# A change to a kernel

A Trainium2 kernel in raw Bass. Each change is traced through the code before it is run; then its result is given, and at the end why.

## The inputs

From the reference program:

~~~python
D_MODEL = 1024
BATCH = 1
SEQ = 256
DEPTH = 2
CHUNK = 64
Q_BLOCK = 128
P_DIM = 256
MLA_HEADS = 8
MLA_NOPE = 64
MLA_ROPE = 32
MLA_V = 64
Q_LORA = 256
KV_LORA = 256
ROPE_BASE = 10000.0
SB_HEADS = 8
SB_DIM = 64
FOX_HEADS = 16
FOX_DIM = 64
D_FF = ((-(-8 * D_MODEL // 3)) + 255) // 256 * 256
DEEPNORM_ALPHA = (2.0 * DEPTH) ** 0.25
DEEPNORM_BETA = (8.0 * DEPTH) ** -0.25
N_EVEN = (DEPTH + 1) // 2
N_ODD = DEPTH // 2
IN_A = Q_LORA + KV_LORA + MLA_ROPE
IN_B = 3 * SB_HEADS * SB_DIM
IN_C = 3 * FOX_HEADS * FOX_DIM + FOX_HEADS
MIX_A = MLA_HEADS * MLA_V + SB_HEADS * SB_DIM
MIX_C = FOX_HEADS * FOX_DIM
DEPTH_2 = 1
D_MIX = D_MODEL
RET_HEADS = 4
RET_DK = 128
RET_DV = 128
RET_CHUNK = 128
NSA_HEADS = 8
NSA_KV_GROUPS = 2
NSA_HPG = NSA_HEADS // NSA_KV_GROUPS
NSA_DH = 64
CMP_LEN = 32
CMP_STRIDE = 16
CMP_HID = 256
SEL_BLOCK = 64
SEL_TOPN = 16
WINDOW = 512
FORCED_SCORE = 1e9
ROPE_THETA = 10000.0
PEER_HEADS = 8
PEER_NKEYS = 128
PEER_TOPK = 16
PEER_DQ = 256
def setup_inputs(seed=0):
    out = dict(first_inputs(seed))
    for name, value in second_inputs(seed + 1).items():
        if name != "x":
            out[name + "_2"] = value
    return out
def setup_inputs(seed=0):
    import zlib
    import numpy as np
    out = dict(_drawn_inputs(seed))
    spreads = {}
    factors = {'a_q_norm': 8.0,
     'a_kv_norm': 8.0,
     'ple_b_gate': 8.0,
     'b_ada_2': 3.448,
     'g_norm_mix_2': 8.0,
     'pe_cmp_k_2': 8.0,
     'pe_cmp_v_2': 8.0,
     'w_cmp_k1_2': 3.569,
     'b_cmp_k1_2': 8.0,
     'w_cmp_k2_2': 3.546,
     'b_cmp_v1_2': 40.966,
     'g_norm_ffn_2': 7.647,
     'g_norm_final_2': 7.789}
    for name, (base, spread) in spreads.items():
        noise = np.random.default_rng([zlib.crc32(name.encode()), seed]).standard_normal(out[name].shape)
        drawn = base * np.exp(spread * noise) if base else spread * noise
        out[name] = __import__('jax').numpy.asarray(drawn.astype(out[name].dtype))
    for name, factor in factors.items():
        out[name] = (out[name] * factor).astype(out[name].dtype)
    return out
~~~

## The kernel

This version passes the check below. Parts that the changes do not touch are left out, as marked.

~~~python
from contextlib import ExitStack
import numpy as np
import concourse.bass as bass
from concourse import mybir
F32 = mybir.dt.float32
F32R = mybir.dt.float32r
U32 = mybir.dt.uint32
ALU = mybir.AluOpType
ACT = mybir.ActivationFunctionType
AX = mybir.AxisListType
ENG = mybir.EngineType
P = 128
S = 256
NT = S // P
D = 1024
KD = D // P
HALF = 512
F = 2816
KF = F // P
ALPHA = 4.0 ** 0.25
# ... lines 21 to 26 left out
RH, RDK = 4, 128
NCB = (S - 32) // 16 + 1
CMPH = 256
NE = 128
PH = 8
TOPK = 16
LEAD = 32
RING = 3
AHEAD = 3
BODY = 2 * RING
# ... lines 37 to 39 left out
KEEP = {}
# ... lines 41 to 57 left out
class Lane:
    def __init__(self, nc, engine, name):
        self.e, self.sem, self.n, self.seen = engine, nc.alloc_semaphore(f"{name}_done"), 0, {}
    def did(self, instruction):
        instruction.then_inc(self.sem, 1)
        self.n += 1
        return (self.sem, self.n)
    def wait(self, *results):
        for r in results:
            if r is None:
                continue
            sem, value = r
            if self.seen.get(id(sem), 0) < value:
                self.e.wait_ge(sem, value)
                self.seen[id(sem)] = value
def build(nc, a, out, dbg=None):
# ... lines 74 to 76 left out
    T, C, V, G = pe.e, act.e, dve.e, pool.e
# ... lines 78 to 84 left out
    def sb(stack, name, shape, dt=F32):
        return stack.enter_context(nc.sbuf_tensor(name, shape, dt))
    def load(engine, dst, src, name):
        sem = nc.alloc_semaphore(f"ld_{name}")
        engine.dma_start(dst, src).then_inc(sem, 16)
        return (sem, 16)
    bank = [base.enter_context(nc.psum_tensor(f"bank{i}", [P, HALF], F32))[:, :] for i in range(8)]
# ... lines 92 to 99 left out
    mod = sb(base, "mod", [P, 6 * KD])
    ga2 = sb(base, "ga2", [P, D])
    gains = sb(base, "gains", [P, 2 * KD])
    nhalf = sb(base, "nhalf", [P, 4])
    ident = keep[:, slice(*KEEP["ident"])]
    iota = keep[:, slice(*KEEP["iota"])]
    ones = keep[:, slice(*KEEP["ones"])]
    def vcol(name, k=0, n=1):
        return vec[:, VEC[name][0] + k:VEC[name][0] + k + n]
    stream = a["stream"]
    pieces = stream.shape[0]
    landed = [nc.alloc_semaphore(f"piece_landed{i}") for i in range(RING)]
    s_high = nc.alloc_semaphore("piece_high")
    s_low = nc.alloc_semaphore("piece_low")
    s_used = nc.alloc_semaphore("piece_used")
    def load_piece(slot, q):
        src = stream[bass.ds(q, 1)].rearrange("a p n -> (a p) n")
        sp.dma_start(ring[slot][:, :], src).then_inc(landed[slot], 16)
# ... lines 118 to 129 left out
    def split(q, i=None, low=V):
        s, rounds = (0, 0) if i is None else (i * BODY, i * (BODY // RING))
# ... lines 132 to 135 left out
        C.activation(wh[q % AHEAD][:, :], ring[slot][:, :], ACT.Copy).then_inc(s_high, 1)
        low.wait_ge(s_high, s + (q + 1))
        low.tensor_tensor(wl[q % AHEAD][:, :], ring[slot][:, :], wh[q % AHEAD][:, :],
                          ALU.subtract).then_inc(s_low, 1)
    def piece_ops(q, s, products):
        T.wait_ge(s_low, s + (q + 1))
        products(wh[q % AHEAD], wl[q % AHEAD]).then_inc(s_used, 1)
    def step(products, low=V):
        q = pos["q"]
        piece_ops(q, 0, products)
        if q + AHEAD < pieces:
            split(q + AHEAD, low=low)
        pos["q"] = q + 1
        ada_step()
        return (s_used, q + 1)
    def mm3(o, left, right, start, stop):
        T.matmul(o, left[0], right[0], start=start, stop=False, skip_group_check=True)
        T.matmul(o, left[0], right[1], start=False, stop=False, skip_group_check=True)
        return T.matmul(o, left[1], right[0], start=False, stop=stop, skip_group_check=True)
    operand = {"ready": []}
# ... lines 156 to 162 stand in the diff
                for kk in range(min(per, nk - k0)):
# ... lines 164 to 169 stand in the diff
                                   (h[:, kk * width:(kk + 1) * width], l[:, kk * width:(kk + 1) * width]),
                                   k == 0, k == nk - 1)
                return last
            done = step(products)
        return done
    def feature_piece(dst, low=V):
        def products(h, l):
            for k in range(KD):
                need_x(k)
                last = mm3(dst, (h[:, k * P:(k + 1) * P], l[:, k * P:(k + 1) * P]),
                           (xh[:, k, :], xl[:, k, :]), k == 0, k == KD - 1)
            return last
        return step(products, low)
    ada = {"next": None, "turn": 0, "every": 2}
    def ada_step():
        n = ada["next"]
        ada["turn"] += 1
        if n is None or n > 6 * KD or not ada["every"] or ada["turn"] % ada["every"]:
            return
        if n < 6 * KD:
            act.wait(ada["done"][n - 2] if n >= 2 else None)
            C.dma_start(ada["tile"][n % 2][:, :], a["w_ada"][n]).then_inc(ada["sem"][n % 2], 16)
        if n >= 1:
            m = n - 1
            t = ada["tile"][m % 2]
            dve.wait((ada["sem"][m % 2], 16 * (m // 2 + 1)), ada["cond"])
            ada["done"].append(dve.did(V.tensor_tensor_reduce(
                out=t[:, :], in0=t[:, :], in1=ada["silu_c"][:, :], scale=1.0, scalar=0.0,
                op0=ALU.mult, op1=ALU.add, accum_out=mod[:, m:m + 1])))
        ada["next"] = n + 1
    def turn(src, dst_banks, ready):
        out = []
        for j in range(KD // 2):
            pe.wait(*ready[j])
            for kk in range(2):
                for t in range(NT):
                    k = 2 * j + kk
                    last = T.transpose(dst_banks[j][:, kk * S + t * P:kk * S + (t + 1) * P],
                                       src[:, t, k * P:(k + 1) * P], ident)
            out.append(pe.did(last))
        return out
    def split_banks(banks, turned, gain=None, bias=None, tmp=None):
        operand["ready"] = []
        highs = []
        for j in range(len(banks) + 1):
            if j < len(banks):
                if gain is None:
                    act.wait(turned[j])
                    src = banks[j][:, :].rearrange("p (a t) -> p a t", a=2)
                else:
# ... lines 220 to 223 left out
                    g = act.did(C.activation(tmp[:, k + 1, :], banks[j][:, S:2 * S], ACT.Identity, bias=bias(k + 1),
                                             scale=gain(k + 1)))
                    act.wait(g)
                    src = tmp[:, k:k + 2, :]
                highs.append((act.did(C.activation(xh[:, 2 * j:2 * j + 2, :], src, ACT.Copy)), src))
            if j > 0:
                i = j - 1
                hi, src = highs[i]
                dve.wait(hi)
                operand["ready"].append(dve.did(V.tensor_tensor(xl[:, 2 * i:2 * i + 2, :], src, xh[:, 2 * i:2 * i + 2, :],
                                                                ALU.subtract)))
# ... lines 235 to 242 left out
    def residual_and_stats(z, st, g, y, scale, banks):
        dve.wait(y)
        gs = slice(g * HALF, (g + 1) * HALF)
        for t in range(NT):
            m = dve.did(V.scalar_tensor_tensor(z[:, t, gs], x[:, t, gs], scale, banks[t][:, :], ALU.mult, ALU.add))
        dve.wait(m)
        for t in range(NT):
            s = dve.did(V.bn_stats(st[:, t, g, :], z[:, t, gs]))
        return s
# ... lines 252 to 278 left out
    def rope(dst, src, cos, sin, h, d, scope_tiles, ready, free=None):
# ... lines 280 to 286 left out
        dve.wait(*ready, free)
# ... lines 288 to 304 left out
    def deliver(j, b, done):
        src = b[:, :].rearrange("p (a t) -> p a t", a=2)
        act.wait(done)
        hi = act.did(C.activation(xh[:, 2 * j:2 * j + 2, :], src, ACT.Copy))
        dve.wait(hi)
        operand["ready"][j] = dve.did(V.tensor_tensor(xl[:, 2 * j:2 * j + 2, :], src, xh[:, 2 * j:2 * j + 2, :],
                                                      ALU.subtract))
    def softmax_heads(units, mask, scale, base, ready, before=(), own_banks=True):
        n = name("sm")
        scope = ExitStack()
# ... lines 315 to 318 left out
        sums = sb(scope, f"{n}_sum", [P, len(units), NT])
        rec = sb(scope, f"{n}_rec", [P, len(units), NT])
        masked, expd, normed, turned, moved, valued = {}, {}, {}, {}, {}, {}
        pe.wait(*ready)
        act.wait(*before)
        for st in range(len(units) + 4):
            ada_step()
            u = st
            if u < len(units):
# ... lines 328 to 347 left out
                expd[u] = act.did(C.activation(pr[u % 4][:, P:384], sc[u % 3][:, P:384], ACT.Exp,
                                               bias=nm[:, u, 1:2], accum_out=sums[:, u, 1:2]))
# ... lines 350 to 378 left out
            if 0 <= u < len(units):
# ... lines 380 to 382 left out
                if h % 4 == 0 and first and h >= 8:
                    pe.wait(operand["ready"][base // 2 + h // 4 - 2])
# ... lines 385 to 389 left out
    def pair_turn(dst, src, ready, banks, scale=1.0):
        done = {}
        for j in range(len(src) // 2):
            b = banks[j % len(banks)]
            pe.wait(*ready, done.get(j - len(banks)))
# ... lines 395 to 401 left out
            done[j] = act.did(C.activation(dst[0:rows, 2 * j:2 * j + 2, :],
                                           b[0:rows, :].rearrange("p (a t) -> p a t", a=2), ACT.Copy,
                                           scale=scale))
# ... lines 405 to 413 left out
    ada["sem"] = [nc.alloc_semaphore(f"ada_landed{i}") for i in range(2)]
# ... lines 415 to 424 left out
        operand["ready"].append(dve.did(V.tensor_tensor(xl[:, js, :], xt_f[:, js, :], xh[:, js, :], ALU.subtract)))
# ... lines 426 to 429 left out
    def load_behind(used, dst, src, nm_):
        G.wait_ge(s_used, used)
# ... lines 432 to 435 left out
    def debug(nm_, ap, ready):
        if dbg is not None and nm_ in dbg:
            sem = nc.alloc_semaphore(f"dbg_{nm_}")
            pool.wait(*ready)
            G.dma_start(dbg[nm_], ap).then_inc(sem, 16)
            for lane in lanes:
                lane.wait((sem, 16))
    def mixer_a():
        scope = ExitStack()
# ... lines 445 to 450 left out
        outer2, scope = scope, ExitStack()
# ... lines 452 to 487 left out
        for dst, b in ((sbq, bank[4:6]), (sbk, bank[6:8]), (sbv, bank[4:6])):
# ... lines 489 to 494 left out
            if dst is sbq:
# ... lines 496 to 505 left out
                for k in range(4):
                    dve.wait(turned[k // 2])
                    g = dve.did(V.tensor_scalar(cT[:, k, :], bank[k // 2][:, (k % 2) * S:(k % 2 + 1) * S],
                                                vcol("qkv_norm", k), None, ALU.mult))
                act.wait(g)
                h = act.did(C.activation(ch[:, :, :], cT[:, :, :], ACT.Copy))
                dve.wait(h)
                lo = dve.did(V.tensor_tensor(cl[:, :, :], cT[:, :, :], ch[:, :, :], ALU.subtract))
# ... lines 514 to 523 left out
        for t in range(NT):
            kc = pool.did(G.tensor_copy(ka[:, t, :, NOPE:QKD], kr_t[:, t:t + 1, :].broadcast_to([P, NH, ROPE])))
        pe.wait(lo)
        y = project((ch[:, 0:2, :], cl[:, 0:2, :]), 2, bank[0:2])
        act.wait(y)
        for t in range(NT):
            qn = act.did(C.activation(qa[:, t, :, 0:NOPE], bank[t][:, :].rearrange("p (h d) -> p h d", h=NH), ACT.Copy))
        pe.wait(sb_done)
        y = project((ch[:, 0:2, :], cl[:, 0:2, :]), 2, [bank[4][:, 0:256], bank[5][:, 0:256]], 256)
# ... lines 533 to 536 left out
        y = project((ch[:, 2:4, :], cl[:, 2:4, :]), 2, bank[6:8])
        act.wait(y)
        for t in range(NT):
            kn = act.did(C.activation(ka[:, t, :, 0:NOPE], bank[6 + t][:, :].rearrange("p (h d) -> p h d", h=NH), ACT.Copy))
        pe.wait(qn)
        y = project((ch[:, 2:4, :], cl[:, 2:4, :]), 2, bank[0:2])
        act.wait(y)
        for t in range(NT):
            vn = act.did(C.activation(va[:, t, :], bank[t][:, :], ACT.Copy))
        barrier()
        q1 = pair_turn(qT, [lambda t, h=h: qa[:, t, h, :] for h in range(NH)], [], bank[0:2])
        k1 = pair_turn(kT, [lambda t, h=h: ka[:, t, h, :] for h in range(NH)], [], bank[2:4])
        q2 = pair_turn(sqT, [lambda t, m=m: sbq[:, t, m * P:(m + 1) * P] for m in range(4)], [], bank[4:6], DH ** -0.5)
        k2 = pair_turn(skT, [lambda t, m=m: sbk[:, t, m * P:(m + 1) * P] for m in range(4)], [], bank[6:8])
        barrier()
# ... lines 552 to 558 stand in the diff
        softmax_heads([(h, qT[0:QKD, h, :], kT[0:QKD, h, :], [va[:, s, h * DH:(h + 1) * DH] for s in range(2)],
                        None, None, True, True) for h in range(NH)], cst("chunked"), QKD ** -0.5, 0, [q1, k1])
        az = sb(scope, "sb_a", [P, NH, 384])
        lz = sb(scope, "sb_l", [P, NH, 384])
        wz = [sb(scope, f"sb_w{i}", [P, 384]) for i in range(2)]
        spz, cum, left, valued, ex, ln = {}, {}, {}, {}, {}, {}
        pe.wait((act.sem, act.n), (dve.sem, dve.n), (pool.sem, pool.n))
        for h in range(NH):
            b = bank[h]
            rs = slice((h % 2) * DH, (h % 2) * DH + DH)
# ... lines 569 to 573 left out
            ab = act.did(C.activation(az[:, h, :], b[:, 0:384], ACT.Abs))
            act.wait(ab)
            ex[h] = act.did(C.activation(lz[:, h, :], az[:, h, :], ACT.Exp, scale=-1.0))
        for h0 in range(0, NH, 2):
            act.wait(ex[h0 + 1])
            ln[h0] = ln[h0 + 1] = act.did(C.activation(lz[:, h0:h0 + 2, :], lz[:, h0:h0 + 2, :], ACT.Ln, bias=1.0))
        for st in range(NH + 1):
            h = st
            if h < NH:
                dve.wait(ln[h])
                s1 = dve.did(V.scalar_tensor_tensor(az[:, h, :], bank[h][:, 0:384], 0.0, lz[:, h, :], ALU.max, ALU.add))
# ... lines 585 to 591 left out
            h = st - 1
            if h >= 0:
                dve.wait(cum[h])
                left[h] = dve.did(V.scalar_tensor_tensor(az[:, h, :], bank[h][:, 0:384], 0.0, cst("past_add"),
                                                         ALU.min, ALU.add))
                act.wait(left[h], valued.get(h - 2))
# ... lines 598 to 607 left out
        scope = ExitStack()
# ... lines 609 to 657 left out
    def ffn(z, st, scope, layer, before):
        hh = sb(scope, f"h_high{layer}", [P, KF, S], F32R)
        hl = sb(scope, f"h_low{layer}", [P, KF, S], F32R)
        sg = [sb(scope, f"silu{layer}_{i}", [P, S]) for i in range(3)]
        hf = [sb(scope, f"h_full{layer}_{i}", [P, S]) for i in range(3)]
        s_silu = nc.alloc_semaphore(f"silu_done{layer}")
        s_gate = nc.alloc_semaphore(f"gate_steps{layer}")
        q0 = pos["q"]
        def tile(u, i):
            n3 = 0 if i is None else i * 3
            s = 0 if i is None else i * BODY
            q = q0 + 2 * u
            ga, gb = bank[u % 3], bank[3 + u % 3]
            for piece, g in ((0, ga), (1, gb)):
                if piece == 0:
                    if i is not None or u >= 3:
                        T.wait_ge(s_gate, 3 * n3 + 3 * (u - 3) + 1 if i is not None else 3 * (u - 3) + 1)
                def products(h, l, g=g):
                    for k in range(KD):
                        if i is None:
                            need_x(k)
                        last = mm3(g[:, 0:S], (h[:, k * P:(k + 1) * P], l[:, k * P:(k + 1) * P]),
                                   (xh[:, k, :], xl[:, k, :]), k == 0, k == KD - 1)
                    return last
                piece_ops(q + piece, s, products)
                split(q + piece + AHEAD, i)
                if piece == 0:
                    C.wait_ge(s_used, s + (q + 1))
                    if i is not None or u >= 3:
                        C.wait_ge(s_gate, 3 * n3 + 3 * (u - 3) + 1)
# ... lines 688 to 694 left out
            V.tensor_tensor(hf[u % 3][:, :], sg[u % 3][:, :], gb[:, 0:S], ALU.mult).then_inc(s_gate, 1)
            V.wait_ge(s_gate, 3 * n3 + (3 * u + 1))
            row = u if i is None else bass.ds(n3 + u, 1)
            hrow = hh[:, row, :] if i is None else hh[:, row, :].rearrange("p a t -> p (a t)")
            lrow = hl[:, row, :] if i is None else hl[:, row, :].rearrange("p a t -> p (a t)")
            V.tensor_copy(hrow, hf[u % 3][:, :]).then_inc(s_gate, 1)
            V.wait_ge(s_gate, 3 * n3 + (3 * u + 2))
            V.tensor_tensor(lrow, hf[u % 3][:, :], hrow, ALU.subtract).then_inc(s_gate, 1)
        for u in range(3):
            tile(u, None)
        with nc.Fori(1, KF // 3, engines=(ENG.PE, ENG.Activation, ENG.DVE)) as i:
            for u in range(3):
                tile(u, i)
        for u in range(3 * (KF // 3), KF):
# ... lines 709 to 726 stand in the diff
        pll = sb(scope, f"p_l{layer}", [P, 2, S], F32R)
        pool.wait((dve.sem, dve.n), (act.sem, act.n), (pe.sem, pe.n))
        return pf, phh, pll, load(G, pf[:, :, :], a["p_fm"][layer], f"p{layer}")
    def ple(scope, layer, last_layer, loaded, x_done):
        pf, phh, pll, ld = loaded
        u = sb(scope, f"ple_u{layer}", [P, NT, D])
        act.wait(ld)
        h = act.did(C.activation(phh[:, :, :], pf[:, :, :], ACT.Copy))
        dve.wait(h)
        p_ready = dve.did(V.tensor_tensor(pll[:, :, :], pf[:, :, :], phh[:, :, :], ALU.subtract))
        sig = {}
        for g in range(2):
            y = project((xh, xl), KD, bank[2 * g:2 * g + 2])
            gs = slice(g * HALF, (g + 1) * HALF)
            for t in range(NT):
                dve.wait(y)
                b = dve.did(V.tensor_tensor(u[:, t, gs], bank[2 * g + t][:, :], rows[:, 4, gs], ALU.add))
                act.wait(b)
                sig[t, g] = act.did(C.activation(u[:, t, gs], u[:, t, gs], ACT.Sigmoid))
        pe.wait(p_ready)
        done = []
        for g in range(2):
            y = project((phh, pll), 2, bank[4 + 2 * g:6 + 2 * g])
            gs = slice(g * HALF, (g + 1) * HALF)
            for t in range(NT):
                dve.wait(y, sig[t, g], x_done)
                m = dve.did(V.tensor_tensor(u[:, t, gs], u[:, t, gs], bank[4 + 2 * g + t][:, :], ALU.mult))
                dve.wait(m)
                done.append(dve.did(V.tensor_tensor(x[:, t, gs], x[:, t, gs], u[:, t, gs], ALU.add)))
        if not last_layer:
            turned = turn(x, bank[0:4], [done[0:2], done[0:2], done[2:4], done[2:4]])
            done = [split_banks(bank[0:4], turned)]
        return done
    ada["next"] = None
    for layer, mixer in ((0, mixer_a), (1, mixer_c)):
        if layer == 1:
            pool.wait((dve.sem, dve.n))
            later["rows"] = load(G, rows[:, :, :], a["rows1"].unsqueeze(0).broadcast_to([P, 5, D]), "rows1")
        if layer == 1:
            ada["every"] = 2
        scope = ExitStack()
        mixer()
        ada["every"] = 0 if layer == 0 else 2
        z = sb(scope, f"z_mix{layer}", [P, NT, D])
        st = sb(scope, f"stats_mix{layer}", [P, NT, 2, 6])
        dve.wait(ld_x)
        for g in range(2):
            y = project((xh, xl), KD, bank[2 * g:2 * g + 2])
            sd = residual_and_stats(z, st, g, y, ALPHA, bank[2 * g:2 * g + 2])
        pool.wait(later["rows"])
        dve.wait(later["rows"])
        lo, xd = layer_norm_into_x(z, st, sd, f"ln1_g{layer}", f"ln1_b{layer}", (rows[:, 0, :], rows[:, 1, :]), scope)
        debug(f"ln1_{layer}", x[:, :, :], [xd])
        scope.close()
        ada["every"] = 2
        scope = ExitStack()
        z = sb(scope, f"z{layer}", [P, NT, D])
        st = sb(scope, f"stats{layer}", [P, NT, 2, 6])
        ple_operand = ple_load(scope, layer)
# ... lines 786 to 806 stand in the diff
        sq = sb(scope, f"{n}_sq", [P, NT, D])
        ss = sb(scope, f"{n}_ss", [P, NT])
        sv = sb(scope, f"{n}_sv", [P, NT])
        rr = sb(scope, f"{n}_rr", [P, NT])
        tmp = sb(scope, f"{n}_tmp", [P, KD, S])
# ... lines 812 to 814 left out
        s2 = dve.did(V.tensor_tensor_reduce(out=sq[:, 1, :], in0=x[:, 1, :], in1=x[:, 1, :], scale=1.0, scalar=0.0,
                                            op0=ALU.mult, op1=ALU.add, accum_out=ss[:, 1:2]))
        dve.wait(s, s2)
        e = dve.did(V.tensor_scalar(sv[:, :], ss[:, :], 1.0 / D, 1e-6, ALU.mult, ALU.add))
# ... lines 819 to 821 left out
        normed = [act.did(C.activation(sq[:, 0, :], x[:, 0, :], ACT.Copy, scale=rr[:, 0:1])),
# ... lines 823 to 825 left out
        return split_banks(banks, turned, lambda k: gains[:, which * KD + k:which * KD + k + 1],
                           lambda k: mod[:, shift + k:shift + k + 1], tmp)
    def row_of(row, dg, col):
        for k in range(KD):
            d_ = dve.did(V.tensor_scalar(dg[:, k, :], ident, mod[:, col + k:col + k + 1], None, ALU.mult))
        pe.wait(d_, (act.sem, act.n))
        for g in range(2):
            last = T.matmul(bank[6 + g][:, :], ones, dg[:, 4 * g:4 * g + 4, :].rearrange("p k n -> p (k n)"),
                            start=True, stop=True)
        b = pe.did(last)
        act.wait(b)
        for g in range(2):
            c = act.did(C.activation(row[:, g * HALF:(g + 1) * HALF], bank[6 + g][:, :], ACT.Copy))
        return row, c
    scope = ExitStack()
    rms_operand(scope, 0, [(dve.sem, dve.n)], bank[4:8])
    release()
    scope.close()
# ... lines 844 to 850 stand in the diff
    rk = sb(inner, "rk", [P, NT, HALF])
    rv = sb(inner, "rv", [P, NT, HALF])
    rg = sb(inner, "rg", [P, NT, HALF])
    nq = sb(inner, "nq", [P, NT, HALF])
    kdup = {n: sb(inner, f"kdup_{n}", [P, NT, 2, 2, DH]) for n in ("kc", "vc", "ks", "kw")}
# ... lines 856 to 862 left out
    freed = {}
    rotated = {}
    rd = None
    for n, (dst, kind) in enumerate(((rq, "r"), (rk, "r"), (rv, None), (rg, "silu"), (nq, "n"))):
        b = bank[2 * (n % 3):2 * (n % 3) + 2]
# ... lines 868 to 874 stand in the diff
                rd, freed[n] = rope(dst[:, t, :].rearrange("p (h d) -> p h d", h=h),
                                    b[t][:, :].rearrange("p (h d) -> p h d", h=h),
                                    tab(f"cos_{kind}", t, d), tab(f"sin_{kind}", t, d), h, d, rtab, [y], rd)
                rotated[n] = rd
            else:
                act.wait(y)
                freed[n] = act.did(C.activation(dst[:, t, :], b[t][:, :], ACT.Silu if kind else ACT.Copy))
    b = bank[4:6]
    pe.wait(freed[2])
    y = project((xh, xl), KD, b)
    for t in range(NT):
# ... lines 886 to 889 left out
        for dup in range(2):
            C.activation(kdup["vc"][:, t, :, dup, :], b[t][:, 256:384].rearrange("p (g d) -> p g d", g=2), ACT.Copy)
        vdone = act.did(C.activation(nvs[:, t, :], b[t][:, 384:512], ACT.Copy))
    b = [bank[0][:, 0:256], bank[1][:, 0:256]]
    pe.wait(freed[3])
    y = project((xh, xl), KD, b, 256)
    for t in range(NT):
# ... lines 897 to 899 left out
        act.wait(freed[6])
        vdone = act.did(C.activation(nvw[:, t, :], b[t][:, 128:256], ACT.Copy))
    pool.wait(rd)
    for i, n in enumerate(("kc", "ks", "kw")):
        for t in range(NT):
# ... lines 905 to 911 stand in the diff
    rqT = sb(inner, "rqT", [P, RH, S])
    rkT = sb(inner, "rkT", [P, RH, S])
    nqT = sb(inner, "nqT", [P, NH // 2, S])
    kT = {n: sb(inner, f"kT_{n}", [P, 2, S]) for n in kdup}
    pt1 = pair_turn(rqT, [lambda t, m=m: rq[:, t, m * P:(m + 1) * P] for m in range(4)], [rotated[0], freed[4]], bank[2:4])
    pt2 = pair_turn(rkT, [lambda t, m=m: rk[:, t, m * P:(m + 1) * P] for m in range(4)], [rotated[1], vdone], bank[4:6])
# ... lines 918 to 920 left out
        last = T.transpose(bank[7][:, t * 32:t * 32 + 3 * NH], gt_f[:, t * P:(t + 1) * P], ident[0:3 * NH, 0:3 * NH])
    td = pe.did(last)
    act.wait(td)
    for t in range(NT):
        gd = act.did(C.activation(gt[:, t, :].rearrange("p (b h) -> p b h", b=3),
                                  bank[7][:, t * 32:t * 32 + 3 * NH].rearrange("p (h b) -> p b h", b=3), ACT.Copy))
    for n, b in zip(("vc", "kc", "ks", "kw"), (bank[0], bank[1], bank[4], bank[5])):
        kTd = pair_turn(kT[n], [lambda t, g=g, n=n: kdup[n][:, t, g, :, :].rearrange("p a d -> p (a d)") for g in range(2)],
                        [vdone, freed[6], pt2] if n == "vc" else [kd], [b])
# ... lines 930 to 932 left out
    def retention_values():
        for h in range(RH):
            pe.wait(taken[h])
            done = pe.did(values(bank[5:7], h * RDK, RDK, att[h], [rv[:, s_, h * RDK:(h + 1) * RDK] for s_ in range(2)]))
# ... lines 937 to 942 left out
        dve.wait(done)
# ... lines 944 to 951 left out
        e = dve.did(V.tensor_scalar(rvr[:, :], rmv[:, :, :, 1].rearrange("p t h -> p (t h)"), 1e-6, None, ALU.add))
# ... lines 953 to 1013 left out
    for n, bias in (("vc", "b_cmp_v"), ("kc", "b_cmp_k")):
        pe.wait(wins_done[n])
        hidden = bank[7 if n == "vc" else 0]
        for k0 in range(0, 16, 4):
            def products(h, l, k0=k0, n=n, hidden=hidden):
                for kk in range(4):
                    k = k0 + kk
                    cs = slice(kk * CMPH, (kk + 1) * CMPH)
                    last = mm3(hidden[0:2 * NCB, 0:CMPH], (whole[n][:, k, :, :].rearrange("p g c -> p (g c)"),
                                                            whole_l[n][:, k, :, :].rearrange("p g c -> p (g c)")),
                               (h[:, cs], l[:, cs]), k == 0, k == 15)
                return last
# ... lines 1026 to 1037 left out
        for m in range(2):
            src = bank[7][:, S + m * 32:S + m * 32 + 2 * NCB].rearrange("p (g c) -> p g c", g=2)
# ... lines 1040 to 1079 left out
    pe.wait(*operand["ready"][0:2], kcd, vcd)
# ... lines 1081 to 1109 left out
    dve.wait(m, gd)
# ... lines 1111 to 1113 left out
    for t in range(NT):
        d_ = dve.did(V.tensor_tensor(pc_[:, t, :, :], pc_[:, t, :, :], csm[:, t, :].unsqueeze(2).broadcast_to([P, NH, 32]),
# ... lines 1116 to 1123 left out
    p2 = act.did(C.activation(pcT[:, :, :], bank[2][:, :].rearrange("p (a t) -> p a t", a=2), ACT.Copy))
# ... lines 1125 to 1131 left out
    for h in range(NH):
        rows_ = slice((h % 2) * DH, (h % 2 + 1) * DH)
# ... lines 1134 to 1139 left out
    for g in range(2):
        gs = slice(g * HALF, (g + 1) * HALF)
        y = project((xh, xl), KD, bank[2 * g:2 * g + 2])
        for t in range(NT):
            dve.wait(y, ga1_done)
            d_ = dve.did(V.tensor_tensor(mix[:, t, gs], bank[2 * g + t][:, :], ga1[:, gs], ALU.mult))
            dve.wait(d_)
            xd = dve.did(V.tensor_tensor(x[:, t, gs], x[:, t, gs], mix[:, t, gs], ALU.add))
    release()
# ... lines 1149 to 1155 stand in the diff
    early.close()
    peer = ExitStack()
    WA = sb(peer, "weighted", [P, NE, S])
    iT = sb(peer, "route_i", [P, S])
    jT = sb(peer, "route_j", [P, S])
    wT = sb(peer, "route_w", [P, S])
    spare = WA[:, LEAD:NE, :].rearrange("p j t -> p (j t)")
# ... lines 1163 to 1173 left out
    keys = carve(2 * PH, NE)
    ld_keys = load(G, keys, a["subkeys"], "subkeys")
    qp = [carve(S) for i in range(2)]
    sc1 = [carve(NT, NE) for i in range(2)]
    sc2 = [carve(NE) for i in range(2)]
# ... lines 1179 to 1183 left out
    for st in range(2 * PH + 1):
        ph = st
        if ph < 2 * PH:
            b = bank[ph % 2]
            pe.wait(moved.get(ph - 2))
            if ph == 0:
                G.wait_ge(s_low, pos["q"] + AHEAD)
            y = feature_piece(b[:, 0:S], low=G)
            act.wait(y, scored.get(ph - 2))
            moved[ph] = act.did(C.activation(qp[ph % 2], b[:, 0:S], ACT.Copy))
        ph = st - 1
# ... lines 1195 to 1203 left out
        copied[ph] = act.did(C.activation(sc1[ph % 2], b2[:, 0:S].rearrange("p (t n) -> p t n", t=NT), ACT.Copy))
# ... lines 1205 to 1216 left out
    s_gelu = nc.alloc_semaphore("gelu_done")
    q0 = pos["q"]
    pe.wait(*copied.values())
    def down(q, s, u, n, first=False):
        if not first:
            T.wait_ge(s_gelu, n + (u - 2))
        def products(h, l):
            for k in range(KD):
                last = mm3(bank[4 + u % 3][:, 0:S], (h[:, k * P:(k + 1) * P], l[:, k * P:(k + 1) * P]),
                           (xh[:, k, :], xl[:, k, :]), k == 0, k == KD - 1)
            return last
        piece_ops(q, s, products)
    def lead_tile(u, i):
        n = 0 if i is None else i * BODY
        down(q0 + u, n, u, n, first=i is None and u < 3)
        split(q0 + u + AHEAD, i, low=G)
        C.wait_ge(s_used, n + (q0 + u + 1))
        row = WA[:, u, :] if i is None else WA[:, bass.ds(n + u, 1), :].rearrange("p a t -> p (a t)")
        C.activation(row, bank[4 + u % 3][:, 0:S], ACT.Gelu_apprx_tanh).then_inc(s_gelu, 1)
    for u in range(BODY):
        lead_tile(u, None)
# ... lines 1238 to 1245 stand in the diff
    TV = carve(NT, PH, TOPK)
    TJ = carve(NT, PH, TOPK, dt=U32)
    AB = carve(2, NT, PH, TOPK, dt=U32)
    ABf = carve(2, NT, PH, TOPK)
    IJ = carve(2, NT, PH, TOPK)
    Wt = carve(NT, PH, TOPK)
# ... lines 1252 to 1255 left out
    for t in range(NT):
        v0 = V16[:, t, 0:2 * PH:2, :].unsqueeze(3).broadcast_to([P, PH, TOPK, TOPK])
        v1 = V16[:, t, 1:2 * PH:2, :].unsqueeze(2).broadcast_to([P, PH, TOPK, TOPK])
        dve.wait((dve.sem, dve.n))
        m = dve.did(V.tensor_tensor(c4, v0, v1, ALU.add))
# ... lines 1261 to 1271 left out
    for t in range(NT):
        s1 = dve.did(V.tensor_tensor(Wt[:, t, :, :], TV[:, t, :, :], TV[:, t, :, 0:1].broadcast_to([P, PH, TOPK]),
                                     ALU.subtract))
    act.wait(s1)
    e_ = act.did(C.activation(Wt, Wt, ACT.Exp))
# ... lines 1277 to 1281 left out
    io16 = iota[:, 0:TOPK].unsqueeze(1).broadcast_to([P, PH * TOPK, TOPK])
    c3 = cand.rearrange("p h (a b) -> p (h a) b", a=TOPK)
    for w in range(2):
        for t in range(NT):
            pos_ = ABf[:, w, t, :, :].rearrange("p h k -> p (h k)").unsqueeze(2).broadcast_to([P, PH * TOPK, TOPK])
            idx_ = I16f[:, t, w:2 * PH:2, :].unsqueeze(2).broadcast_to([P, PH, TOPK, TOPK])
            dve.wait((dve.sem, dve.n))
            m = dve.did(V.tensor_tensor(c3, pos_, io16, ALU.is_equal))
# ... lines 1290 to 1292 left out
            picked = dve.did(V.tensor_reduce(IJ[:, w, t, :, :], c4, AX.X, ALU.add))
    dve.wait(e_)
    m = dve.did(V.tensor_reduce(wsum, Wt, AX.X, ALU.add))
    dve.wait(m)
    m = dve.did(V.reciprocal(wsum, wsum))
    dve.wait(m)
# ... lines 1299 to 1311 stand in the diff
    scope = ExitStack()
# ... lines 1313 to 1320 stand in the diff
    s_wm = nc.alloc_semaphore("route_multiplied")
    dve.wait(rdone)
    V.wait_ge(s_gelu, LEAD)
    pool.wait(rdone)
    GROUPS = 4
    def route_group(u, i):
        n = 0 if i is None else i * GROUPS
        tok = TB * u if i is None else i * (GROUPS * TB) + TB * u
        o_i, o_j, b = oh_i[u % 2], oh_j[u % 2], bank[u % GROUPS]
        toks = slice(tok, tok + TB) if i is None else bass.ds(tok, TB)
# ... lines 1331 to 1348 stand in the diff
            last = T.matmul(b[:, k * P:(k + 1) * P], o_i[:, k, :], o_j[:, k, :], start=True, stop=True,
                            skip_group_check=True)
        last.then_inc(s_wp, 1)
    def copy_group(u, i):
        n = 0 if i is None else i * GROUPS
        tok = TB * u if i is None else i * (GROUPS * TB) + TB * u
        toks = slice(tok, tok + TB) if i is None else bass.ds(tok, TB)
        by_tile = bank[u % GROUPS][:, :].rearrange("p (t j) -> p j t", t=TB)
        C.wait_ge(s_wp, n + (u + 1))
        C.activation(WA[:, LEAD:NE, toks], by_tile[:, LEAD:NE, :], ACT.Copy).then_inc(s_wc, 1)
    def multiply_lead(u, i):
        n = 0 if i is None else i * GROUPS
        tok = TB * u if i is None else i * (GROUPS * TB) + TB * u
        dst = WA[:, 0:LEAD, slice(tok, tok + TB) if i is None else bass.ds(tok, TB)]
        V.wait_ge(s_wc, n + (u + 1))
        V.tensor_tensor(dst, dst, bank[u % GROUPS][:, :].rearrange("p (t j) -> p j t", t=TB)[:, 0:LEAD, :],
                        ALU.mult).then_inc(s_wm, 1)
    for u in range(GROUPS):
# ... lines 1367 to 1371 left out
    with nc.Fori(1, S // TB // GROUPS, engines=(ENG.PE, ENG.Activation, ENG.DVE, ENG.Pool)) as i:
        for u in range(GROUPS):
# ... lines 1374 to 1376 left out
    copy_group(S // TB - 1, None)
    for u in (S // TB - 2, S // TB - 1):
        multiply_lead(u, None)
    for lane in lanes:
        lane.wait((s_wc, S // TB), (s_wm, S // TB))
    scope.close()
    scope = ExitStack()
# ... lines 1384 to 1386 left out
    s_weighed = nc.alloc_semaphore("tile_weighed")
    s_parts = nc.alloc_semaphore("weighted_parts")
    def tile_row(j, n):
        return WA[:, j, :] if isinstance(n, int) else WA[:, bass.ds(n + j, 1), :].rearrange("p a t -> p (a t)")
# ... lines 1391 to 1398 left out
    def parts(u, n, used, s):
# ... lines 1400 to 1403 left out
        V.tensor_tensor(wal[u % 3][:, :], tile_row(u, n), wah[u % 3][:, :], ALU.subtract).then_inc(s_parts, 1)
    def up(q, s, u, n):
        T.wait_ge(s_parts, n * 2 + (2 * u + 2))
        plain = isinstance(n, int)
        def products(h, l):
            for t in range(NT):
                ts = slice(t * P, (t + 1) * P)
                for g in range(2):
                    gs = slice(g * HALF, (g + 1) * HALF)
                    last = mm3(bank[2 * g + t][:, :], (wah[u % 3][:, ts], wal[u % 3][:, ts]), (h[:, gs], l[:, gs]),
                               plain and u == 0, plain and u == NE - 1)
            return last
# ... lines 1416 to 1445 left out
    V.wait_ge(s_weighed, NE - LEAD)
# ... lines 1447 to 1454 left out
    G.wait_ge(s_low, pieces - RING + 1)
# ... lines 1456 to 1461 left out
    scope = ExitStack()
# ... lines 1463 to 1467 left out
    for t in range(NT):
        for g in range(2):
            gs = slice(g * HALF, (g + 1) * HALF)
            dve.wait(ga2_done)
# ... lines 1472 to 1480 left out
    s_out = nc.alloc_semaphore("out_written")
# ... lines 1482 to 1487 left out
def constants():
# ... lines 1489 to 1519 left out
    keep = np.concatenate([np.eye(P), np.broadcast_to(idx[None, :], (P, P)), np.ones((P, P))], 1).astype(np.float32)
    return keep, early
def two_tiles(w):
    k, n = w.shape
    return w.reshape(k // 256, 2, P, n // HALF, HALF).transpose(3, 0, 2, 1, 4).reshape(-1, P, PIECE)
def four_tiles(w):
    return w.reshape(-1, 4, P, 256).transpose(0, 2, 1, 3).reshape(-1, P, PIECE)
def eight_tiles(w):
    w = np.pad(w, ((0, 0), (0, -w.shape[1] % P)))
    return w.reshape(KD, P, -1, P).transpose(2, 1, 0, 3).reshape(-1, P, PIECE)
def one_tile(w):
    return w.reshape(-1, P, PIECE)
def between(a, b):
    return np.stack([a, b], 1).reshape(-1, P, PIECE)
def layouts(i):
    g = {k: np.asarray(v) for k, v in i.items()}
    a_in, c_in, w2_in = g["a_w_in"][0], g["c_w_in"][0], g["w_in_2"][0]
    uq = g["a_w_uq"][0].reshape(256, NH, QKD)
# ... lines 1538 to 1544 stand in the diff
    up = g["peer_up_2"][0].reshape(NE, NE, D).transpose(1, 0, 2)
    experts = np.concatenate([down[:LEAD], between(down[LEAD:], up[:NE - LEAD]), up[NE - LEAD:]])
    seq = [two_tiles(a_in[:, :512]), eight_tiles(a_in[:, 512:544]), two_tiles(a_in[:, 544:]),
           two_tiles(uq[:, :, :NOPE].reshape(256, 512)), uq_rope,
           two_tiles(ukv[:, :, :NOPE].reshape(256, 512)), two_tiles(ukv[:, :, NOPE:].reshape(256, 512)),
           two_tiles(g["a_w_out"][0]), *ffn(0),
           eight_tiles(c_in[:, 3072:]), two_tiles(c_in[:, :3072]), two_tiles(g["c_w_out"][0]), *ffn(1),
           two_tiles(w2_in[:, :2560]), two_tiles(kv[:, [0, 2, 1, 3]].reshape(D, 512)),
           four_tiles(kv[:, [4, 5]].reshape(D, 256)), eight_tiles(w2_in[:, 3328:]),
           four_tiles(g["w_cmp_v1_2"][0]), four_tiles(g["w_cmp_k1_2"][0]), two_tiles(g["w_out_2"][0]),
           eight_tiles(g["w_peer_q_2"][0]), experts]
# ... lines 1556 to 1560 left out
    vec = {"qkv_norm": np.concatenate([col(g["a_q_norm"][0]), col(g["a_kv_norm"][0])], 1),
           "g_mix": col(g["g_norm_mix_2"][0]), "g_ffn": col(g["g_norm_ffn_2"][0]), "b_ada": col(g["b_ada_2"][0]),
# ... lines 1563 to 1571 left out
    return {
# ... lines 1573 to 1579 left out
        "subkeys": g["peer_subkeys_2"][0].reshape(2 * PH, NE, P).transpose(2, 0, 1),
# ... lines 1581 to 1592 left out
~~~

## The check

Each version is built for the chip and then run in the instruction-level simulator with its race detector on. The run must end, and the outputs must be finite and agree with the reference within bounds. A version can fail by a data race, a semaphore race, a deadlock, NaN or inf, wrong values, a read of memory that it has not written, or a refusal by the build. The simulator fills memory that was never written with NaN and refuses most reads of bytes that still belong to an earlier tile.

## Change 1, to the kernel above

~~~diff
--- before.py
+++ after.py
@@ -156,7 +156,7 @@
     def need_x(k):
         if operand["ready"]:
             pe.wait(operand["ready"][k // 2])
-    def project(left, nk, dst, width=HALF):
+    def project(left, nk, dst, width=HALF, need=None):
         per = PIECE // width
         for k0 in range(0, nk, per):
             def products(h, l, k0=k0):
@@ -164,6 +164,8 @@
                     k = k0 + kk
                     if left[0] is xh:
                         need_x(k)
+                    if need:
+                        need(k)
                     for t in range(NT):
                         ts = slice(t * P, (t + 1) * P)
                         last = mm3(dst[t], (left[0][:, k, ts], left[1][:, k, ts]),
@@ -552,7 +554,7 @@
         scope.close()
         scope = ExitStack()
         ada["next"] = 0
-        ada["every"] = 1
+        ada["every"] = 2
         act.wait(later["c"])
         ada["cond"] = act.did(C.activation(ada["silu_c"][:, :], ada["silu_c"][:, :], ACT.Silu))
         new_operand()
@@ -709,18 +711,11 @@
             tile(u, None)
         pos["q"] = q0 + 2 * KF
         sums = [bank[6], bank[7], bank[1], bank[4]]
-        for k in range(KF):
-            def products(h, l, k=k):
-                pe.wait((s_gate, 3 * max(k + 1, KF - 2)))
-                for t in range(NT):
-                    ts = slice(t * P, (t + 1) * P)
-                    for g in range(2):
-                        gs = slice(g * HALF, (g + 1) * HALF)
-                        last = mm3(sums[2 * g + t][:, :], (hh[:, k, ts], hl[:, k, ts]), (h[:, gs], l[:, gs]),
-                                   k == 0, k == KF - 1)
-                return last
-            y = step(products)
-        return [residual_and_stats(z, st, g, y, ALPHA, sums[2 * g:2 * g + 2]) for g in range(2)][1]
+        for g in range(2):
+            y = project((hh, hl), KF, sums[2 * g:2 * g + 2],
+                        need=lambda k: pe.wait((s_gate, 3 * max(k + 1, KF - 2))))
+            done = residual_and_stats(z, st, g, y, ALPHA, sums[2 * g:2 * g + 2])
+        return done
     def ple_load(scope, layer):
         pf = sb(scope, f"p_f{layer}", [P, 2, S])
         phh = sb(scope, f"p_h{layer}", [P, 2, S], F32R)
@@ -786,21 +781,23 @@
         sd = ffn(z, st, scope, layer, xd)
         lo, xd = layer_norm_into_x(z, st, sd, f"ln2_g{layer}", f"ln2_b{layer}", (rows[:, 2, :], rows[:, 3, :]), scope)
         debug(f"ln2_{layer}", x[:, :, :], [xd])
+        if layer == 1:
+            ada["every"] = 1
+            while ada["next"] <= 6 * KD:
+                ada_step()
+            mb = dve.did(V.tensor_tensor(mod[:, :], mod[:, :], vcol("b_ada", 0, 6 * KD), ALU.add))
+            dve.wait(mb)
+            V.scalar_tensor_tensor(gains[:, 0:KD], mod[:, KD:2 * KD], 1.0, vcol("g_mix", 0, KD), ALU.add, ALU.mult)
+            gd = dve.did(V.scalar_tensor_tensor(gains[:, KD:2 * KD], mod[:, 4 * KD:5 * KD], 1.0, vcol("g_ffn", 0, KD),
+                                                ALU.add, ALU.mult))
+            dve.wait(gd)
         ada["every"] = 0
         done = ple(scope, layer, layer == 1, ple_operand, xd)
         release()
         debug(f"ple_{layer}", x[:, :, :], done)
         scope.close()
-    while ada["next"] <= 6 * KD:
-        ada_step()
     barrier()
     layers.close()
-    mb = dve.did(V.tensor_tensor(mod[:, :], mod[:, :], vcol("b_ada", 0, 6 * KD), ALU.add))
-    dve.wait(mb)
-    V.scalar_tensor_tensor(gains[:, 0:KD], mod[:, KD:2 * KD], 1.0, vcol("g_mix", 0, KD), ALU.add, ALU.mult)
-    gd = dve.did(V.scalar_tensor_tensor(gains[:, KD:2 * KD], mod[:, 4 * KD:5 * KD], 1.0, vcol("g_ffn", 0, KD),
-                                        ALU.add, ALU.mult))
-    dve.wait(gd)
     debug("mod", mod[:, :], [gd])
     def rms_operand(scope, which, x_done, banks):
         n = name("rms")
@@ -844,7 +841,7 @@
     scope = ExitStack()
     mix = sb(scope, "mix2", [P, NT, D])
     ga1_row = sb(scope, "ga1", [P, D])
-    ga1_diag = sb(scope, "ga1_diag", [P, KD, P])
+    row_diag = sb(scope, "row_diag", [P, KD, P])
     inner = ExitStack()
     rtab = [sb(inner, f"rope_n{i}", [P, HALF]) for i in range(2)]
     rq = sb(inner, "rq", [P, NT, HALF])
@@ -868,7 +865,9 @@
         pe.wait(freed.get(n - 3))
         y = project((xh, xl), KD, b)
         if n == 0:
-            ga1, ga1_done = row_of(ga1_row, ga1_diag, 2 * KD)
+            ga1, ga1_done = row_of(ga1_row, row_diag, 2 * KD)
+            dve.wait(ga1_done)
+            ga2, ga2_done = row_of(ga2, row_diag, 5 * KD)
         for t in range(NT):
             if kind in ("r", "n"):
                 h, d = (RH, RDK) if kind == "r" else (NH, DH)
@@ -905,7 +904,7 @@
             for dup in range(2):
                 kd = pool.did(G.tensor_copy(kdup[n][:, t, :, dup, :],
                                             krot[:, t, i, :].rearrange("p (g d) -> p g d", g=2)))
-    pe.wait(vdone)
+    pe.wait(ga2_done)
     y = feature_piece(bank[7][:, 0:S])
     act.wait(y)
     s = act.did(C.activation(gt_f[:, :], bank[7][0:3 * NH, 0:S], ACT.Sigmoid))
@@ -1149,7 +1148,6 @@
     debug("x2", x[:, :, :], [xd])
     scope.close()
     scope = ExitStack()
-    ga2, ga2_done = row_of(ga2, sb(scope, "ga2_diag", [P, KD, P]), 5 * KD)
     rms_operand(scope, 1, [xd], bank[4:8])
     release()
     scope.close()
@@ -1238,8 +1236,6 @@
     with nc.Fori(1, LEAD // BODY, engines=(ENG.PE, ENG.Activation, ENG.Pool)) as i:
         for u in range(BODY):
             lead_tile(u, i)
-    for u in range(LEAD - LEAD % BODY, LEAD):
-        lead_tile(u, None)
     q1 = q0 + LEAD
     cand = carve(PH, TOPK * TOPK)
     cand2 = carve(PH, TOPK * TOPK)
@@ -1299,13 +1295,18 @@
     for t in range(NT):
         wd = dve.did(V.tensor_tensor(Wt[:, t, :, :], Wt[:, t, :, :], wsum[:, t, :].unsqueeze(2).broadcast_to([P, PH, TOPK]),
                                      ALU.mult))
-    for n_, (src, ready) in enumerate(((IJ[:, 0], picked), (IJ[:, 1], picked), (Wt, wd))):
+    def turn_route(n_, src, ready, dst):
         pe.wait(ready)
         for t in range(NT):
             last = T.transpose(bank[1 + n_][:, t * P:(t + 1) * P], src[:, t, :, :].rearrange("p h k -> p (h k)"), ident)
         r_ = pe.did(last)
         act.wait(r_)
-        rdone = act.did(C.activation((iT, jT, wT)[n_][:, :], bank[1 + n_][:, 0:S], ACT.Copy))
+        return act.did(C.activation(dst[:, :], bank[1 + n_][:, 0:S], ACT.Copy))
+    turn_route(0, IJ[:, 0], picked, iT)
+    turn_route(1, IJ[:, 1], picked, jT)
+    for u in range(LEAD - LEAD % BODY, LEAD):
+        lead_tile(u, None)
+    rdone = turn_route(2, Wt, wd, wT)
     debug("iT", iT[:, :], [rdone])
     debug("jT", jT[:, :], [rdone])
     debug("wT", wT[:, :], [rdone])
@@ -1313,8 +1314,8 @@
     TB = 4
     oh_i = [sb(scope, f"onehot_i{i}", [P, TB, NE]) for i in range(2)]
     oh_j = [sb(scope, f"onehot_j{i}", [P, TB, NE]) for i in range(2)]
+    s_oe = nc.alloc_semaphore("onehot_i_plain")
     s_oi = nc.alloc_semaphore("onehot_i_done")
-    s_dj = nc.alloc_semaphore("iota_minus_j")
     s_oj = nc.alloc_semaphore("onehot_j_steps")
     s_wp = nc.alloc_semaphore("route_product")
     s_wc = nc.alloc_semaphore("route_copied")
@@ -1331,18 +1332,22 @@
         if i is not None or u >= 2:
             V.wait_ge(s_wp, n + (u - 1))
             G.wait_ge(s_wp, n + (u - 1))
-        for k in range(TB):
-            one = slice(tok + k, tok + k + 1) if i is None else bass.ds(tok + k, 1)
-            last = V.tensor_scalar(o_i[:, k, :], iota, iT[:, one], wT[:, one], ALU.is_equal, ALU.mult)
-        last.then_inc(s_oi, 1)
-        G.tensor_tensor(o_j[:, :, :], iota.unsqueeze(1).broadcast_to([P, TB, NE]),
-                        jT[:, toks].unsqueeze(2).broadcast_to([P, TB, NE]), ALU.subtract).then_inc(s_dj, 1)
-        C.wait_ge(s_dj, n + (u + 1))
-        C.activation(o_j[:, :, :], o_j[:, :, :], ACT.Abs).then_inc(s_oj, 1)
-        C.wait_ge(s_oj, n * 2 + (2 * u + 1))
-        C.activation(o_j[:, :, :], o_j[:, :, :], ACT.Relu, scale=-1.0, bias=1.0).then_inc(s_oj, 1)
+        def over_rows(t_):
+            return t_[:, toks].unsqueeze(2).broadcast_to([P, TB, NE])
+        iota_b = iota.unsqueeze(1).broadcast_to([P, TB, NE])
+        V.tensor_tensor(o_i[:, :, :], iota_b, over_rows(iT), ALU.is_equal).then_inc(s_oe, 1)
+        G.wait_ge(s_oe, n + (u + 1))
+        G.tensor_tensor(o_i[:, :, :], o_i[:, :, :], over_rows(wT), ALU.mult).then_inc(s_oi, 1)
+        if u == GROUPS - 1:
+            G.tensor_tensor(o_j[:, :, :], iota_b, over_rows(jT), ALU.subtract).then_inc(s_oj, 1)
+            C.wait_ge(s_oj, n * 3 + (3 * u + 1))
+            C.activation(o_j[:, :, :], o_j[:, :, :], ACT.Abs).then_inc(s_oj, 1)
+            C.wait_ge(s_oj, n * 3 + (3 * u + 2))
+            C.activation(o_j[:, :, :], o_j[:, :, :], ACT.Relu, scale=-1.0, bias=1.0).then_inc(s_oj, 1)
+        else:
+            V.tensor_tensor(o_j[:, :, :], iota_b, over_rows(jT), ALU.is_equal).then_inc(s_oj, 3)
         T.wait_ge(s_oi, n + (u + 1))
-        T.wait_ge(s_oj, n * 2 + (2 * u + 2))
+        T.wait_ge(s_oj, n * 3 + (3 * u + 3))
         if i is not None:
             T.wait_ge(s_wm, n + (u - GROUPS + 1))
         for k in range(TB):
@@ -1538,7 +1543,7 @@
     ukv = g["a_w_ukv"][0].reshape(256, NH, 128)
     uq_rope = np.pad(uq[:, :, NOPE:].reshape(2, P, 256).transpose(1, 0, 2).reshape(1, P, HALF), ((0, 0), (0, 0), (0, HALF)))
     def ffn(l):
-        return [between(eight_tiles(g["ffn_w1"][l]), eight_tiles(g["ffn_w3"][l])), one_tile(g["ffn_w2"][l]),
+        return [between(eight_tiles(g["ffn_w1"][l]), eight_tiles(g["ffn_w3"][l])), two_tiles(g["ffn_w2"][l]),
                 two_tiles(g["ple_w_gate"][l]), two_tiles(g["ple_w_proj"][l])]
     kv = w2_in[:, 2560:3328].reshape(D, 6, P)
     down = g["peer_down_2"][0].reshape(NE, NE, KD, P).transpose(1, 3, 2, 0).reshape(NE, P, PIECE)
~~~

### Trace

1. The diff, hunk by hunk.
 - `project`: new argument `need`, called per k.
 - `mixer_a`: `ada["every"]` goes from 1 to 2.
 - `ffn`: the down product runs through `project` per g, on banks 6, 7 and then 1, 4. `ffn_w2` is packed with `two_tiles`.
 - Layer 1: `mod` and `gains` are finished before `ple`, and the block after the barrier is removed.
 - `row_diag` serves both rows, and `ga2` is built at n == 0 through banks 6 and 7.
 - Before the bank 7 `feature_piece`, `pe.wait(vdone)` becomes `pe.wait(ga2_done)`. The later `ga2` row is removed.
 - Lead tiles 30 and 31 move between route transposes (banks 1, 2, 3).
 - Routing: `s_oe` is new, `s_dj` is gone, `s_oj` counts 3 per group, and one-hots are built on V, G and C.

2. Down product. A piece has 1024 columns, so `per` = 2 and each g takes 22/2 = 11 pieces. `two_tiles` gives 2 × 11 = 22 pieces with g outermost, matching the loop, and `one_tile` also gave 22. Is a bank overwritten early? Tile 19 used banks 1 and 4. Its third increment is 3·20 = 60, and `need(0)` waits for 60. For k = 20 the wait is 63, for k = 21 it is 66. While DVE reads banks 6 and 7 for g = 0, PE writes 1 and 4. The order holds.

3. Conditioning columns. 49 firings (n = 0..48) are needed. Does the `mod` add follow the last `accum_out` on DVE with no wait? The Trainium skill's VectorE page says its DRAIN does not make a same-engine read-after-write safe. The last `ada_step` itself leaves no DVE wait. Turns at every = 2: 12 in the first softmax and 22 in ffn 0. Layer 1 has 25 input pieces, about 20 softmax turns for 16 heads, 8 output pieces and 22 in ffn 1. That is about 109 turns, enough for at least 54 firings, so the last one falls before the end of the layer 1 down product and the `while` makes no trip. `residual_and_stats` then does `dve.wait(m)` on a later DVE count, which covers it. The mixer's call lines are left out, but the printed count closes this.

4. `gains` and `mod` are read only after `barrier()`. `vcol` data was already used this way, so moving the block loses no reader's order.

5. Rows. Can the second `row_of` overwrite `row_diag` while PE reads it? `dve.wait(ga1_done)` follows ACT copies that waited for PE's matmuls. The second pass over banks 6 and 7 has `pe.wait(d_, (act.sem, act.n))`. `ga2` is in `base`, the diagonal is 4 KiB as before, and `ga2_diag` disappears.

6. Bank 7. Its last reader before `feature_piece` is ACT's `ga2` copy, which `ga2_done` covers. `pt1` writes banks 2 and 3 behind `freed[4]`. `pt2` still waits for `vdone`, as does the "vc" turn. At the removed later row, the transposes into banks 4 to 7 wait for `normed`, produced after the ACT and DVE chain. Closed.

7. Lead tiles. LEAD = 32 and BODY = 6: the loop ends at u = 29, leaving 30 and 31. Tile 30 waits `s_gelu` ≥ 28, so bank 4 from tile 27 is free; tile 31 uses bank 5. Its split for piece q0+30 came from tile 27. The route turns use banks 1, 2 and 3, and WA rows 30 and 31 are outside `spare`. `V.wait_ge(s_gelu, LEAD)` still precedes the multiply. No circular wait appears.

8. Routing operands: all inputs are fp32 in SBUF, no PSUM operand reaches G, and shapes are [128, 4, 128]. `o_i` is written by V behind `s_wp`, multiplied by G behind `s_oe`, and read by PE behind `s_oi`. For group 3, `s_oe` ≥ 4 and `s_oi` ≥ 4 each have a single incrementing engine. These are ordered.

9. `s_oj` in groups 0, 1, 2: V adds 3 each, giving 3, 6, 9. In group 3, G adds 1 after the subtract, then C adds 1 after Abs and 1 after Relu. C waits for 3·3+1 = 10 and then 11; PE waits for 12. Is G's increment ordered after V's first 9? G waits `s_oe` ≥ 4, which V raises after the group 2 `o_j` operation, so yes.

10. Is the next V increment ordered after group 3's? Group 4 is i = 1, u = 0, n = 4. V does `V.wait_ge(s_wp, n + (u - 1))`, which is `s_wp` ≥ 3. That says PE finished group 2, and says nothing of group 3. V then writes `o_i[0]` and `o_j[0]`, and `.then_inc(s_oj, 3)` can take the count from 9 to 12 while G is still in its group 3 multiply or subtract.

11. Consequence: C's wait for 10, meant for G's subtract, and its wait for 11 can both be met by V's +3. PE's group 3 wait for 12 can be met too, with `o_j[1]` not yet built.

12. Might another V wait close the gap? `multiply_lead` waits `s_wc`. Its calls in the loop are left out, but the tail runs `copy_group` for 63 and `multiply_lead` for 62 and 63, which shows a lag of two groups. Before group 4, V would thus wait for the copy of group 1 only. V has no wait on `s_oi`, and its `s_wp` wait reaches only group 2. The same pattern recurs mid-loop: for i = 8, groups 0 to 3 have n = 32, C waits for 96+10 = 106, and V's next group waits only `s_wp` ≥ 35, with the count going from 105 to 108. The last group, 63, has no successor and is clean.

13. The printed lines show no engine synchronisation at the loop edge; waits with absolute counts across trips carry the order. Within one trip groups 0 to 2 are V only, so the fault lies at every junction from a u = 3 group to the next.

14. Weighing. Steps 2 to 8 close. Steps 10 to 12 leave one semaphore with increments from V and from G/C that nothing orders, and waits either can satisfy. A data race on `o_j[1]` would follow from the same cause, but the ambiguous wait comes first. The forecast is a semaphore race.

Verdict before the run: it fails with a semaphore race (chance of passing: 8 in 100).

### Result

The version failed with a semaphore race.

~~~text
SemaphoreRace: Activation (I-9238) waits for semaphore $134 onehot_j_steps >= 10, which can be met by DVE (I-9220) (incremented it to 9), Pool (I-9236) (incremented it to 10) and also by DVE (I-9220) (incremented it to 9), DVE (I-9292) (incremented it to 13): on hardware the wait may pass after either.
~~~

## Trying a fix

Step 10 found it. Activation's wait for 10 belongs to group 3. DVE I-9220 made 9 in group 2 and Pool I-9236 made 10. DVE I-9292, which made 13, is group 4's unordered +3. That +3 must follow group 3's last increment, to 12.

~~~diff
--- before.py
+++ after.py
@@ -1346,4 +1346,6 @@
             C.activation(o_j[:, :, :], o_j[:, :, :], ACT.Relu, scale=-1.0, bias=1.0).then_inc(s_oj, 1)
         else:
+            if i is not None and u == 0:
+                V.wait_ge(s_oj, n * 3)
             V.tensor_tensor(o_j[:, :, :], iota_b, over_rows(jT), ALU.is_equal).then_inc(s_oj, 3)
         T.wait_ge(s_oi, n + (u + 1))
~~~

Before group 4, V now waits for 12: 9 from itself, 1 from G, 2 from C. Its +3 then follows both C waits and every increment that PE's wait for 12 counts; each trip repeats this. Group 3's chain needs nothing from V's group 4, so no deadlock should arise. No memory or semaphore is added. The main risk is a later fault that this race hid, in the loop or the weighing of the tiles. Chance of passing: 87 in 100.

The patched version passed the check.

The run confirms that ordering V's `+3` behind group 3 clears the race, and that no later fault was hidden for the check; it was not run on a chip. The patch cures the fault, but adds more order than the data needs: V's `o_j[0]` for the next trip can no longer overlap G's and C's steps on `o_j[1]`. Every printed junction is covered by the wait on `n * 3`, so none remains to mend.

## Why change 1 failed

The deciding rule comes from the message: an increment that a wait does not count, but that can meet it in place of one that it counts, must be ordered after that wait, or after the increments that it counts. The version before the change kept it: G alone incremented `s_dj` and C alone `s_oj`.

A chip could be harmed (not run). The Trainium skill's architecture overview says engines run in parallel and synchronise only through semaphores. Abs could therefore read `o_j[1]` before the subtract lands, and PE's wait for 12 could pass early.

The trace in hindsight. The forecast was right, and by the real cause. Steps 10 and 11 decided it, and they hold. Recounted: the junction out of trip 8 waits for 106 while V can take the count from 105 to 108; 109 turns are enough for at least 54 firings against 49 needed. Step 12 inferred the place of `multiply_lead` from the tail, since its calls in the loop are left out; the message shows that no wait there ordered V's increment behind C's wait. Step 3 also rested on a turn count with mixer lines left out. The patched version passing supports steps 2 to 8 for the simulator only. The possible data race on `o_j[1]` has the same cause, and the patched version lacks it.

To carry over. When work on one buffer is divided among engines by group, check every semaphore that several engines now increment: for each wait, ask whether an increment that it does not count can arrive before the increments that it counts.
